# A change to a kernel

A Trainium2 kernel in Tile. Each change is traced through the code before it is run; then its result is given, and at the end why.

## The inputs

From the reference program:

~~~python
D_MODEL = 1024
BATCH = 1
SEQ = 256
DEPTH = 2
DEC_BATCH = 8
DEC_SEQ = 1
PAST_LEN = 256
PAGE_SIZE = 128
HEAD_DIM = 64
D_SB = D_MODEL // 2
D_RWKV = D_MODEL // 2
N_HEADS_SB = D_SB // HEAD_DIM
N_HEADS_RWKV = D_RWKV // HEAD_DIM
RANK_DECAY = D_MODEL // 16
RANK_ICLR = D_MODEL // 16
RANK_GATE = D_MODEL // 8
SB_COLS = 3 * D_SB
RWKV_SPLITS = [D_RWKV, 2 * D_RWKV, 3 * D_RWKV, 3 * D_RWKV + RANK_DECAY, 3 * D_RWKV + RANK_DECAY + RANK_ICLR]
RWKV_COLS = 3 * D_RWKV + RANK_DECAY + RANK_ICLR + RANK_GATE
IN_COLS = SB_COLS + RWKV_COLS
Q_BLOCK = 128
SB_BIAS_LO = -7.0
SB_BIAS_HI = -4.0
S5_GROUP = 16
S5_GROUPS = D_MODEL // S5_GROUP
S5_STATE = 64
D_FF = ((8 * D_MODEL // 3 + 127) // 128) * 128
N_EVEN = (DEPTH + 1) // 2
N_ODD = DEPTH // 2
DN_ALPHA = (2.0 * DEPTH) ** 0.25
DN_BETA = (8.0 * DEPTH) ** -0.25
LN_EPS = 1e-5
GN_EPS = 64e-5
kernel_name = 'hybrid_sb_rwkv7_s5_macaron_deepnorm_step'
_first_inputs = setup_inputs
_narrow_inputs = setup_inputs
~~~

The reference program's inputs, by name, type and shape:

~~~text
x_prompt: float32 [1, 256, 1024]
x_sample: float32 [8, 1, 1024]
cache_k_sb: float32 [1, 20, 128, 8, 64]
cache_v_sb: float32 [1, 20, 128, 8, 64]
page_table: int32 [8, 2]
state_wkv: float32 [1, 8, 8, 64, 64]
state_shift: float32 [1, 8, 1792]
state_s5: float32 [1, 8, 64, 64, 2]
ln_g: float32 [2, 3, 1024]
ln_b: float32 [2, 3, 1024]
ffn1_wg: float32 [2, 1024, 2816]
ffn1_wu: float32 [2, 1024, 2816]
ffn1_wd: float32 [2, 2816, 1024]
ffn2_wg: float32 [2, 1024, 2816]
ffn2_wu: float32 [2, 1024, 2816]
ffn2_wd: float32 [2, 2816, 1024]
w_in_even: float32 [1, 1024, 3328]
w_out_even: float32 [1, 1024, 1024]
sb_bias: float32 [1, 8]
mu_shift: float32 [1, 1792]
w0: float32 [1, 512]
w_w2: float32 [1, 64, 512]
a0: float32 [1, 512]
w_a2: float32 [1, 64, 512]
w_g2: float32 [1, 128, 512]
k_k: float32 [1, 512]
k_a: float32 [1, 512]
r_k: float32 [1, 8, 64]
gn_g: float32 [1, 512]
gn_b: float32 [1, 512]
lam_re: float32 [1, 64, 64]
lam_im: float32 [1, 64, 64]
log_dt: float32 [1, 64]
b_re: float32 [1, 64, 64, 16]
b_im: float32 [1, 64, 64, 16]
c_re: float32 [1, 64, 16, 64]
c_im: float32 [1, 64, 16, 64]
d_skip: float32 [1, 1024]
w_glu_out: float32 [1, 1024, 1024]
w_glu_gate: float32 [1, 1024, 1024]
~~~

## The kernel

This version passes the check below. Parts that the changes do not touch are left out, as marked.

~~~python
import math
from contextlib import ExitStack, contextmanager
import numpy as np
import concourse.bass as bass
import concourse.tile as tile
from concourse import mybir
F32 = mybir.dt.float32
F32R = mybir.dt.float32r
BF16 = mybir.dt.bfloat16
I32 = mybir.dt.int32
AF = mybir.ActivationFunctionType
ALU = mybir.AluOpType
AX = mybir.AxisListType
PSUM = bass.MemoryType.PSUM
DRAM = bass.MemoryType.DRAM
NP = 256
NB = 8
NT = NP + NB
NO = NT + 2
D = 1024
KD = 8
KF = 22
ALPHA = 4.0 ** 0.25
LN_EPS = 1e-5
GN_EPS = 64e-5
NEG = -1e30
EXP_LN = 6
PIO2 = (1.5703125, 0.00048375129699707031, 7.549789948768648e-08)
LN2 = (0.693359375, -2.12194440e-4)
BPC = 8
G1 = 3
# ... lines 32 to 39 stand in the diff
NVEC = 138
BURST = 4
C_ONES = 0
C_BONE = 128
C_GRAM = 256
C_ID = 384
C_TRI = 512
C_SEL = 640
C_ALL = 768
C_LVL = 896
C_SCAN = 1280
C_HEAD = C_SCAN + NT
C_DM = C_HEAD + 8
C_CEN = C_DM + 64
NCST = C_CEN + 128
def constants():
    c = np.zeros((128, NCST), np.float32)
    p = np.arange(128)[:, None]
    f = np.arange(128)[None, :]
    c[:, C_ONES:C_ONES + 128] = 1.0 / D
    c[:, C_BONE:C_BONE + 128] = (p // 64 == f // 64)
    t = f % 64
    c[:, C_GRAM:C_GRAM + 128] = np.where(f < 64, t > p % 64, t >= p % 64)
    c[:, C_ID:C_ID + 128] = (p == f)
    c[:, C_TRI:C_TRI + 128] = -1.0 * (p >= f)
    half, b, h = p // 64, (p // 8) % 8, p % 8
    g, m, bb = f // 32, (f % 32) // 8, f % 8
    c[:, C_SEL:C_SEL + 128] = (g % 2 == half) & (b == bb) & (h == 2 * m + g // 2)
    c[:, C_ALL:C_ALL + 128] = -1.0
    for i in range(6):
        w = 2 ** i
        t = np.arange(64)[None, :]
        s = p % 64
        c[:, C_LVL + 64 * i:C_LVL + 64 * i + 64] = ((t // w) % 2 == 1) & (s // w == t // w - 1)
    c[:, C_SCAN:C_SCAN + NT] = 1.0
    c[:, C_SCAN:C_SCAN + NP:64] = 0.0
    c[:, C_SCAN + NP:C_SCAN + NT] = 0.0
    c[:, C_HEAD:C_HEAD + 8] = (p % 32 == np.arange(8)[None, :])
    f = np.arange(64)[None, :]
    c[:, C_DM:C_DM + 64] = (p % 64 == f)
    f = np.arange(128)[None, :]
    c[:, C_CEN:C_CEN + 128] = (p == f) - (p // 64 == f // 64) / 64.0
    return c
def select():
    p, i, g = np.arange(128)[:, None, None], np.arange(4)[None, :, None], np.arange(32)[None, None, :]
    return (p == 4 * g + i).astype(np.float32)
def gu(layer, f, first):
    o = []
    if first:
        for k in range(KD):
            for m in range(G1):
                o += [(f + "_wg", layer, k, m), (f + "_wu", layer, k, m)]
    for m in range(G1 if first else 0, KF):
        o += [(f + "_wg", layer, k, m) for k in range(KD)]
        o += [(f + "_wu", layer, k, m) for k in range(KD)]
    o += [(f + "_wd", layer, k, m) for m in range(KD) for k in range(KF)]
# ... lines 96 to 102 stand in the diff
GG = 2
def odd_order():
    def glu(k, ms):
        return [(w, 0, k, m) for m in ms for w in ("w_glu_out", "w_glu_gate")]
    o = []
    for k in range(KD - 1):
        o += glu(k, range(GG))
    for k in range(KD - 1):
        o += glu(k, [GG])
    for k in range(KD - 1, KD):
        o += glu(k, range(GG + 1))
    for m in range(GG + 1, KD):
        o += [("w_glu_out", 0, k, m) for k in range(KD)]
        o += [("w_glu_gate", 0, k, m) for k in range(KD)]
    return o
def weight_order():
    return (gu(0, "ffn1", True) + even_order() + gu(0, "ffn2", True)
            + gu(1, "ffn1", True) + odd_order() + gu(1, "ffn2", True))
def chunks(n):
    at, sizes = [0], [2, 4] + [2 * G1] * (KD - 1)
    while at[-1] < n:
        at.append(min(n, at[-1] + (sizes.pop(0) if sizes else BPC)))
    return at
SPLIT = 3
BANKS = dict(A=2, B=3, C=1, D=2)
class Stream:
    def __init__(self, tc, dram, order, raw_p, w_p, ahead):
        self.tc, self.nc, self.dram, self.order = tc, tc.nc, dram, order
        self.raw_p, self.w_p, self.ahead = raw_p, w_p, ahead
        self.at = chunks(len(order))
        self.n = len(self.at) - 1
        self.cur = 0
        self.next_load = 0
        self.next_split = 0
        self.pos = 0
        self.tiles, self.raws = {}, []
        self.hold = False
        self.after = None
    def load(self, c):
        nc = self.nc
        w = (self.at[c + 1] - self.at[c]) * 128
        raw = self.raw_p.tile([128, BPC * 128], F32, tag="raw", name="raw")
        with ExitStack() as e:
            if self.after:
                e.enter_context(self.tc.issue_after(self.after.ins))
            nc.sync.dma_start(out=raw[:, :w], in_=self.dram[c, :, :w])
        self.raws.append(raw)
    def split(self, c):
        nc = self.nc
        raw = self.raws.pop(0)
        w = (self.at[c + 1] - self.at[c]) * 128
        wh = self.w_p.tile([128, BPC * 128], F32R, tag="wh", name="wh")
        wl = self.w_p.tile([128, BPC * 128], F32R, tag="wl", name="wl")
        nc.scalar.copy(wh[:, :w], raw[:, :w])
        nc.vector.tensor_tensor(out=wl[:, :w], in0=raw[:, :w], in1=wh[:, :w], op=ALU.subtract)
        self.tiles[c] = (wh, wl)
    def take(self, key):
        assert self.order[self.pos] == key, (self.order[self.pos], key)
        if self.pos == self.at[self.cur + 1]:
            self.cur += 1
        c, b = self.cur, self.pos - self.at[self.cur]
        while self.next_load < min(c + 1 + self.ahead, self.n):
            self.load(self.next_load)
            self.next_load += 1
        while self.next_split < min(c + 1 + SPLIT * (not self.hold), self.n):
            self.split(self.next_split)
            self.next_split += 1
        self.pos += 1
        if b == 0:
            self.tiles.pop(c - 1, None)
        wh, wl = self.tiles[c]
        return wh[:, b * 128:(b + 1) * 128], wl[:, b * 128:(b + 1) * 128]
class Trunk:
    def __init__(self, ctx, tc, a, order):
        self.tc, self.nc, self.a = tc, tc.nc, a
        nc = self.nc
        def pool(n, b, **k):
            return ctx.enter_context(tc.tile_pool(name=n, bufs=b, **k))
        self.const = pool("const", 1)
        self.xp = pool("xp", 1)
# ... lines 183 to 185 left out
        self.ws = Stream(tc, a["w"], order, pool("raw", 3), pool("w", 4), 3)
# ... lines 187 to 217 left out
    def banks(self, **groups):
        self.groups = {tag: list(g) for tag, g in groups.items()}
    def ps(self, shape, name, tag="mm"):
        g = self.groups[tag].pop(0)
        self.groups[tag].append(g)
        t = self.psum.tile([128, 512], F32, tag=g, name=name, bufs=BANKS[g])
        n = int(np.prod(shape[1:]))
        t = t[:shape[0], :n]
        if len(shape) == 3:
            t = t.rearrange("p (a b) -> p a b", b=shape[2])
        elif len(shape) == 4:
            t = t.rearrange("p (a b c) -> p a b c", b=shape[2], c=shape[3])
        return t
    def block(self, ps, key, xh, xl, start, stop, full=False):
        wh, wl = self.ws.take(key)
        mm = self.nc.tensor.matmul
# ... lines 234 to 236 left out
        mm(ps, lhsT=wh, rhs=xh, start=start, stop=False)
        mm(ps, lhsT=wh, rhs=xl, start=False, stop=False)
# ... lines 239 to 245 left out
    def advance(self):
        with self.tc.issue_after(self.last_v.ins):
            next(self.side, None)
    def new_r(self, ln, raw=True, tmp=None, pool=False):
        nc = self.nc
        self.r = self.xp.tile([128, KD, NT], F32, tag="r", name="r")
        self.raw = raw
        self.dk = tmp or (lambda: self.sp.tile([128, NT], F32, tag="h", name="dk"))
        self.add = (nc.gpsimd if pool else nc.vector).tensor_tensor
        if raw:
            self.rh = self.xp.tile([128, KD, NO], F32R, tag="rh", name="rh")
            self.rl = self.xp.tile([128, KD, NO], F32R, tag="rl", name="rl")
            s = slice(ln * 16, ln * 16 + 16)
            nc.gpsimd.tensor_copy(self.rh[:, :, NT:NO], self.gbh[:, s].rearrange("p (k t) -> p k t", t=2))
            nc.gpsimd.tensor_copy(self.rl[:, :, NT:NO], self.gbl[:, s].rearrange("p (k t) -> p k t", t=2))
        self.acc = self.sp.tile([128, NT], F32, tag="acc", name="acc", bufs=1)
        self.sq = self.sp.tile([128, NT], F32, tag="sq", name="sq", bufs=1)
    def put_r(self, ln, m, ps, base=None):
        nc = self.nc
        mm = nc.tensor.matmul
# ... lines 266 to 273 left out
        if self.raw:
            last = [nc.scalar.activation(self.rh[:, m, :NT], r, AF.Copy, scale=self.g(ln, m))]
# ... lines 276 to 279 left out
        if m == H - 1:
            mu = self.ps([128, NT], "mu", "ms")
            mm(mu, lhsT=self.ones, rhs=self.acc, start=True, stop=True)
            self.nmu = self.xp.tile([128, NT], F32, tag="mu", name="nmu")
            nc.scalar.activation(self.nmu, mu, AF.Copy, scale=-float(KD // H))
            nc.vector.scalar_tensor_tensor(out=self.acc, in0=self.nmu, scalar=float(H), in1=self.acc, op0=ALU.mult, op1=ALU.add)
        for k in () if m < H - 1 else range(H) if m < H else [m]:
# ... lines 287 to 289 left out
            last = [nc.scalar.activation(t, d, AF.Square)]
# ... lines 291 to 300 left out
        if self.raw:
            self.last_v = nc.vector.scalar_tensor_tensor(out=self.rl[:, m, :NT], in0=r, scalar=self.g(ln, m),
                                                         in1=self.rh[:, m, :NT], op0=ALU.mult, op1=ALU.subtract)
# ... lines 304 to 307 left out
    def stats(self):
# ... lines 309 to 311 left out
        nc.scalar.activation(d2, self.dl, AF.Square)
        self.rstd = self.xp.tile([128, NT], F32, tag="rstd", name="rstd")
        self.last_v = tt(out=self.rstd, in0=self.var, in1=d2, op=ALU.subtract)
        nc.scalar.activation(self.rstd, self.rstd, AF.Sqrt, bias=self.eps[:, 0:1])
# ... lines 316 to 324 left out
    def norm_block(self, ln, k, split=True):
        nc = self.nc
        nc.scalar.activation(self.xn[:, k, :], self.unit(k), AF.Identity, scale=self.g(ln, k), bias=self.b(ln, k))
# ... lines 328 to 337 left out
    def new_x(self, split=True):
        self.xn = self.xp.tile([128, KD, NT], F32, tag="xn", name="xn")
        if split:
            self.new_h()
    def new_h(self):
        self.xh = self.xp.tile([128, KD, NT], F32R, tag="xh", name="xh")
        self.xl = self.xp.tile([128, KD, NT], F32R, tag="xl", name="xl")
# ... lines 345 to 352 left out
    def ffn(self, layer, f, ln_in, ln_out, raw=True):
        nc = self.nc
        with ExitStack() as ctx:
# ... lines 356 to 361 left out
            ps = [self.ps([128, NO if raw_in else NT], f"raw{i}") for i in range(2 * G1)]
            xh, xl = (self.rh, self.rl) if raw_in else (self.xh, self.xl)
            for k in range(KD):
                if not raw_in:
                    self.split_block(k)
                for m in range(G1):
                    for i, w in enumerate(("_wg", "_wu")):
# ... lines 369 to 383 left out
            else:
                self.new_x()
                done = 0
                for m in range(G1):
# ... lines 388 to 390 left out
                    nc.scalar.activation(sg, tg, AF.Silu, bias=bg)
                    h = self.sp.tile([128, NT], F32, tag="h", name="h")
                    nc.vector.scalar_tensor_tensor(out=h, in0=tu, scalar=bu, in1=sg, op0=ALU.add, op1=ALU.mult)
                    nc.scalar.activation(hh[:, m, :], h, AF.Copy, scale=0.5)
# ... lines 395 to 410 left out
            self.new_r(ln_out, raw)
            for m in range(KD):
# ... lines 413 to 417 left out
                    self.advance()
                self.ws.hold = m == KD - 2
                if first and m == KD - 2:
                    for _ in self.side:
                        pass
            self.stats()
    def even(self, ln_in, ln_out):
        with ExitStack() as ctx:
            self.rw = ctx.enter_context(self.tc.tile_pool(name="rw", bufs=1))
            self._even(ctx, ln_in, ln_out)
    def tw(self, shape, name, bufs=None, tag=None, dt=F32):
        return self.rw.tile(shape, dt, tag=tag or name, name=name, bufs=bufs)
    def slot(self, shape, name, dt=F32):
        return self.rw.tile(shape, dt, tag="slot", name=name, bufs=11)
    def page(self, shape, name):
        return self.rw.tile(shape, F32, tag="pg", name=name, bufs=5)
    def tmp(self, shape, name):
        return self.rw.tile(shape, F32, tag="tmp", name=name, bufs=6)
    def in_proj(self, mb, ps, raw):
        nc, a = self.nc, self.a
        if raw:
            t, bias = self.fix(ps)
            src, kw = t, dict(bias=bias)
        else:
            src, kw = ps[:, :NT], {}
        if mb < WR:
            which, m = divmod(mb, 4)
            dst = (self.q_t, self.k_t, self.v_t)[which][:, m, :]
            nc.scalar.activation(dst, src, AF.Identity, scale=0.125 if which == 0 else 1.0, **kw)
            return
        i = mb - WR
        pb = self.tw([128, NT + 1], "pb", bufs=4)
        nc.gpsimd.memset(pb[:, 0:1], 0.0)
        nc.scalar.activation(pb[:, 1:], src, AF.Identity, **kw)
        nc.gpsimd.tensor_copy(self.sh_out[:, i, :], pb[:, NP:NP + 1 + NB])
        df = self.tw([128, NT], "df", tag="pb", bufs=4)
        nc.gpsimd.tensor_tensor(out=df[:, :NP], in0=pb[:, 0:NP], in1=pb[:, 1:NP + 1], op=ALU.subtract)
        nc.gpsimd.tensor_tensor(out=df[:, NP:], in0=self.sh_in[:, i, :], in1=pb[:, NP + 1:], op=ALU.subtract)
        if mb == WDA:
            dst = self.wda
        elif mb == WGD:
            dst = self.gd
        else:
            dst = getattr(self, {WR: "r_t", WKR: "kr_t", WVR: "vr_t"}[mb // 4 * 4])[:, mb % 4, :]
        nc.vector.scalar_tensor_tensor(out=dst, in0=df, scalar=self.v(V_MU, i), in1=pb[:, 1:], op0=ALU.mult, op1=ALU.add)
    def _even(self, ctx, ln_in, ln_out):
        nc, a, cst = self.nc, self.a, self.cst
        mm = nc.tensor.matmul
        raw = ln_in is not None
        bone = cst[:, C_BONE:C_BONE + 128]
        lora = [self.page([128, 512], f"lora{i}") for i in range(2)]
        g2 = self.tw([128, 512], "g2")
        for i in range(2):
            h, o = slice(64 * i, 64 * i + 64), slice(64 - 64 * i, 128 - 64 * i)
            nc.scalar.dma_start(out=lora[i][h], in_=a["lora"][h])
            nc.gpsimd.memset(lora[i][o], 0.0)
        nc.scalar.dma_start(out=g2, in_=a["g2"])
        self.sh_in = self.tw([128, 14, NB], "sh_in")
        nc.scalar.dma_start(out=self.sh_in, in_=a["shift"])
        self.sh_out = self.tw([128, 14, NB + 1], "sh_out")
        sbb = self.tw([128, 8], "sbb")
        nc.scalar.dma_start(out=sbb, in_=a["sb_bias"])
        pt = self.tw([128, 16], "pt", dt=I32)
        nc.scalar.dma_start(out=pt, in_=a["pages"].to_broadcast([128, 16]))
        iot = self.tw([128, 16], "iot", dt=I32)
        nc.gpsimd.iota(iot, pattern=[[0, 16]], base=0, channel_multiplier=1)
        idx = self.tw([128, 16], "idx", dt=I32)
        nc.gpsimd.tensor_scalar(out=idx, in0=pt, scalar1=128.0, scalar2=None, op0=ALU.mult)
        nc.gpsimd.tensor_tensor(out=idx, in0=idx, in1=iot, op=ALU.add)
        hv = self.tw([128, 16], "hv")
        nc.gpsimd.tensor_scalar(out=hv[:, 0:8], in0=self.vec[:, V_W0:V_W0 + 8], scalar1=0.5, scalar2=None, op0=ALU.mult)
        nc.gpsimd.tensor_scalar(out=hv[:, 8:12], in0=self.vec[:, V_KA:V_KA + 4], scalar1=0.5, scalar2=None, op0=ALU.mult)
        nc.gpsimd.tensor_scalar(out=hv[:, 12:16], in0=self.vec[:, V_KA:V_KA + 4], scalar1=-0.5, scalar2=1.0,
                                op0=ALU.mult, op1=ALU.add)
        idb = self.tw([128, 128], "idb", dt=BF16)
        nc.gpsimd.tensor_copy(idb, self.ident)
        nmb = self.tw([128, 256], "nmb", dt=BF16)
        nc.gpsimd.memset(nmb[:, 128:256], 0.0)
        nc.gpsimd.tensor_scalar(out=nmb[:, 0:128], in0=cst[:, C_TRI:C_TRI + 128], scalar1=-NEG, scalar2=None, op0=ALU.mult)
        self.wda = self.tmp([128, NT], "wda")
# ... lines 498 to 504 stand in the diff
        self.new_x()
        for i, mb in enumerate(FIRST_IN):
            self.in_proj(mb, ps[i], True)
# ... lines 508 to 513 stand in the diff
        self.r_t = self.slot([128, 4, NT], "r_t")
        for mb in NEXT_IN:
            next(prep, None)
            for _ in self.proj(mb):
# ... lines 518 to 528 stand in the diff
        side, samples, states = self.other_half(bone, sbb, idb, nmb), self.samples(sbb, idx), self.sample_rwkv()
        tokens = self.rwkv_tokens(bone)
        while self.stage < 1:
            next(side)
        self.last = [self.last_mm]
        for i, _ in enumerate(self.rwkv_inverse()):
            if self.stage < 3:
                next(side)
            if i < BURST:
                next(side)
            if i >= 4 and i % 3 == 2:
                next(tokens, None)
            if i > 5 and (i % 2 or i > 24):
                next(samples, None)
        while self.stage < 3:
            next(side)
        for _ in tokens:
            pass
        gate = self.rwkv_gate()
        for i, _ in enumerate(self.rwkv_chain(bone)):
            next(gate, None)
            next(side, None)
            next(side, None)
            if i in (0, 4, 7, 10, 13):
                next(states, None)
            next(samples, None)
            if i % 4 == 0:
                next(samples, None)
        for _ in states:
            next(side, None)
            next(samples, None)
        self.rwkv_out(3, bone)
        self.stage = 4
        for c in range(3):
            self.split_out(self.YT, 4, slice(c * 64, c * 64 + 64))
        self.split_out(self.YT, 4, slice(192, NT))
        for _ in samples:
            next(side, None)
        for _ in side:
            pass
        self.new_r(ln_out, tmp=lambda: self.tmp([128, NT], "dk"), pool=True)
        for m in range(KD):
            self.ws.hold = m == KD - 1
            ps = self.ps([128, NT], "po", ("mm", "rk")[m % 2])
            for k in range(4, 8):
                self.block(ps, ("w_out_even", 0, k, m), self.oh[:, k, :], self.ol[:, k, :], k == 4, k == 7)
            self.put_r(ln_out, m, ps, self.xn[:, m, :])
        self.stats()
# ... lines 577 to 588 stand in the diff
        self.stage = 3
        yield from self.attention(sbb, idb, nmb)
        for s in (slice(0, 128), slice(128, NP)):
            self.split_out(self.q_t, 0, s)
            yield
        while not self.sampled:
            yield
        self.split_out(self.q_t, 0, slice(NP, NT))
        while self.stage < 4:
            yield
        for m in range(KD):
            ps = self.ps([128, NT], "po", ("mm", "at")[m % 2])
            self.last = [self.gv] if m else []
            with self.behind():
                for k in range(4):
                    self.block(ps, ("w_out_even", 0, k, m), self.oh[:, k, :], self.ol[:, k, :], k == 0, k == 3)
            nc.vector.scalar_tensor_tensor(out=self.xn[:, m, :], in0=self.xn[:, m, :], scalar=ALPHA, in1=ps,
                                           op0=ALU.mult, op1=ALU.add)
            yield
    def samples(self, sbb, idx):
        self.sampled = False
        yield from self.sample_scores(sbb, idx)
        yield from self.sample_values(idx)
        self.sampled = True
    def proj(self, mb):
        ps = self.ps([128, NT], "pi")
        for k in range(KD):
            with self.behind():
                self.block(ps, ("w_in_even", 0, k, mb), self.xh[:, k, :], self.xl[:, k, :], k == 0, k == KD - 1)
            if k % 2 and k < KD - 1:
                yield
        self.in_proj(mb, ps, False)
        yield
    def load_exp_ln(self):
        return self.nc.scalar.add_instruction(mybir.InstLoadActFuncSet(
            act_func_set_id=EXP_LN, name=self.nc.get_next_instruction_name(), engine=mybir.EngineType.Activation, ins=[], outs=[]))
    def rwkv_first(self, lora, hv):
        nc = self.nc
        mm = nc.tensor.matmul
        wa = self.tmp([128, NT], "wa")
        nc.scalar.activation(wa[0:64], self.wda[0:64], AF.Tanh)
        nc.vector.tensor_copy(wa[64:128], self.wda[64:128])
        nc.scalar.activation(self.gd, self.gd, AF.Tanh, scale=0.5)
        nc.vector.tensor_scalar(out=self.gd, in0=self.gd, scalar1=0.5, scalar2=0.5, op0=ALU.mult, op1=ALU.add)
        self.lw, self.ti = self.slot([128, 4, NT], "lw"), self.slot([128, 4, NT], "ti")
        for m in range(4):
            pz = self.ps([128, NT], "pz", "rk")
            mm(pz, lhsT=lora[0][:, m * 128:m * 128 + 128], rhs=wa, start=True, stop=True)
            nc.scalar.activation(self.lw[:, m, :], pz, AF.Tanh, scale=0.5, bias=hv[:, m:m + 1])
            pa = self.ps([128, NT], "pa", "rk")
            mm(pa, lhsT=lora[1][:, m * 128:m * 128 + 128], rhs=wa, start=True, stop=True)
            last = nc.scalar.activation(self.ti[:, m, :], pa, AF.Tanh, scale=0.5, bias=hv[:, 4 + m:5 + m])
        with self.tc.issue_after(last.ins):
# ... lines 642 to 652 stand in the diff
        mm = nc.tensor.matmul
        E1 = self.slot([128, 4, 4, 65], "E1")
        En = self.slot([128, 4, NP], "En")
        nc.gpsimd.memset(E1[:, :, :, 0:1], 1.0)
        self.sv = sv = self.sp.tile([128, 4, 6, NB], F32, tag="h", name="sv")
        ar = self.xp.tile([128, 4, 4, 2, 64], F32, tag="rl", name="ar")
        self.AR = lambda m, h2, c: ar[h2 * 64:h2 * 64 + 64, m, c]
        self.K = K = self.slot([128, 4, NP], "K")
        self.B = B = self.slot([128, 4, NP], "B")
        self.eC = self.tw([128, 4, 4], "eC")
        scan_mask = cst[:, C_SCAN:C_SCAN + NT]
        c4 = lambda t: t.rearrange("p (c t) -> p c t", t=64)
        yield
        for m in range(4):
            kr, lw, ti = self.kr_t[:, m, :], self.lw[:, m, :], self.ti[:, m, :]
            sq = self.tmp([128, NT], "t0")
            nc.scalar.activation(sq, kr, AF.Square, scale=self.v(V_KK, m))
            pn = self.ps([128, NT], "pn", "rk")
            mm(pn, lhsT=bone, rhs=sq, start=True, stop=True)
            rn = self.tmp([128, NT], "t1")
            nc.vector.tensor_scalar(out=sq, in0=pn, scalar1=1e-24, scalar2=None, op0=ALU.max)
            self.rsqrt(rn, sq)
            kk = self.tmp([128, NT], "kk")
            nc.vector.scalar_tensor_tensor(out=kk, in0=kr, scalar=self.v(V_KK, m), in1=rn, op0=ALU.mult, op1=ALU.mult)
            nc.vector.tensor_scalar(out=lw, in0=lw, scalar1=1.0, scalar2=None, op0=ALU.add)
            cs = self.tmp([128, NT], "cs")
            nc.vector.tensor_tensor_scan(out=cs, data0=scan_mask, data1=lw, initial=0.0, op0=ALU.mult, op1=ALU.add)
            with self.tc.issue_after(self.tables.ins):
                nc.scalar.activation(E1[:, m, :, 1:65], c4(cs[:, :NP]), AF.Exp, scale=-CW)
                nc.scalar.copy(self.eC[:, m, :, None], E1[:, m, :, 64:65])
# ... lines 683 to 693 stand in the diff
            nc.gpsimd.tensor_tensor(out=K[:, m, :], in0=kf[:, :NP], in1=En[:, m, :], op=ALU.mult)
            for i, x in ((2, kf), (4, kk), (5, kki)):
                nc.gpsimd.tensor_copy(sv[:, m, i, :], x[:, NP:])
            yield
        for m in range(4):
            r = self.r_t[:, m, :]
            nc.vector.tensor_tensor(out=ar[:, m, :, 1, :], in0=c4(r[:, :NP]), in1=E1[:, m, :, 1:65], op=ALU.mult)
            nc.gpsimd.tensor_copy(sv[:, m, 0, :], r[:, NP:])
    def rwkv_tokens(self, bone):
        nc = self.nc
        self.GK = [self.slot([128, 8, 128], f"GK{i}") for i in range(2)]
        yield from self.gram(self.K, self.GK, "at")
        for src, name in ((self.B, "BT"), (self.K, "KT")):
            dst = self.slot([128, 16, 64], name)
            setattr(self, name, dst)
            yield from self.to_tokens(src, dst)
        while self.stage < 2:
            yield
        self.bon = self.slot([128, 4, NT], "bon")
        for m in range(4):
            vr = self.vr_t[:, m, :]
            nc.gpsimd.tensor_copy(self.sv[:, m, 3, :], vr[:, NP:])
            rk = self.tmp([128, NT], "t0")
            nc.vector.scalar_tensor_tensor(out=rk, in0=self.r_t[:, m, :], scalar=self.v(V_RK, m), in1=self.ti[:, m, :],
                                           op0=ALU.mult, op1=ALU.mult)
            pb = self.ps([128, NT], "pbn", "at")
            nc.tensor.matmul(pb, lhsT=bone, rhs=rk, start=True, stop=True)
            nc.vector.tensor_tensor(out=self.bon[:, m, :], in0=vr, in1=pb, op=ALU.mult)
        yield
        self.VT = self.slot([128, 16, 64], "VT")
        yield from self.to_tokens(self.vr_t, self.VT)
    def to_tokens(self, src, dst):
        nc = self.nc
        d = dst.rearrange("p (m x) j -> p m x j", m=4)
        for m2 in range(2):
            ps = self.ps([128, 4, 128], "tok", "at")
            for i in range(4):
                m, w = 2 * m2 + i // 2, i % 2
                nc.tensor.matmul(ps[:, i, :], lhsT=src[:, m, w * 128:w * 128 + 128], rhs=self.ident, is_transpose=True,
                                 start=True, stop=True)
            for h2 in range(2):
                for c2 in range(2):
                    o = d[h2 * 64:h2 * 64 + 64, 2 * m2:2 * m2 + 2, c2::2, :]
                    i = ps[c2 * 64:c2 * 64 + 64].rearrange("p (m w) j -> p m w j", m=2)[:, :, :, h2 * 64:h2 * 64 + 64]
                    nc.scalar.copy(o, i)
            yield
    def gram(self, x, out, banks):
        nc = self.nc
        gm = self.cst[:, C_GRAM:C_GRAM + 128]
        for q in range(4):
            ps = self.ps([128, 4, 128], "gram", banks)
            for c in range(4):
                for h2 in range(2):
                    h = slice(64 * h2, 64 * h2 + 64)
                    last = nc.tensor.matmul(ps[h, c, :], lhsT=x[h, q, c * 64:c * 64 + 64], rhs=self.AR(q, h2, c), start=True, stop=True)
            nc.vector.tensor_tensor(out=out[q // 2][:, q % 2 * 4:q % 2 * 4 + 4, :], in0=ps,
                                    in1=gm[:, None, :].to_broadcast([128, 4, 128]), op=ALU.mult)
            if banks == "rk":
                self.last[0] = last
            yield
    def rwkv_inverse(self):
        nc, cst = self.nc, self.cst
        mm = nc.tensor.matmul
        H = [slice(0, 64), slice(64, 128)]
        self.GB = GB = [self.slot([128, 8, 128], f"GB{i}") for i in range(2)]
        yield from self.gram(self.B, GB, "rk")
        i64 = cst[:, C_DM:C_DM + 64]
        ib = i64[:, None, :].to_broadcast([128, 8, 64])
        self.gate = self.slot([128, 4, NT], "X")
        X = self.gate.rearrange("p m t -> p (m t)")[:, :1024].rearrange("p (x j) -> p x j", j=64)
        XT = self.slot([128, 16, 64], "XT")
        S = [slice(0, 8), slice(8, 16)]
        def pairs(ps, lhsT, rhs):
            for j in range(8):
                for h in H:
                    self.last[0] = self.anchor = mm(ps[h, j, :], lhsT=lhsT(h, j), rhs=rhs(h, j), start=True, stop=True)
        for lv in range(6):
            lm = cst[:, None, C_LVL + 64 * lv:C_LVL + 64 * lv + 64].to_broadcast([128, 8, 64])
            P = {}
            for i, s in enumerate(S):
                NTl = self.tw([128, 8, 64], "ss", bufs=2)
                nc.vector.tensor_tensor(out=NTl, in0=GB[i][:, :, 0:64], in1=lm, op=ALU.mult)
                ps = self.ps([128, 8, 64], "pP", "rk")
# ... lines 777 to 786 left out
            for i, s in enumerate(S):
                if lv < 5:
                    ps = self.ps([128, 8, 64], "pX", "rk")
# ... lines 790 to 792 left out
                ps = self.ps([128, 8, 64], "pXT", "rk")
# ... lines 794 to 797 left out
    def rwkv_chain(self, bone):
        nc = self.nc
        mm = nc.tensor.matmul
        H = [slice(0, 64), slice(64, 128)]
        GB, GK, XT, BT, KT, VT = self.GB, self.GK, self.XT, self.BT, self.KT, self.VT
        self.YT = self.slot([128, 4, NT], "YT")
        S = None
        for c in range(4):
            gi = lambda G, m, h, w: G[m // 2][H[h], m % 2 * 4 + c, w * 64:w * 64 + 64]
            pw = self.ps([128, 4, 64], "pW", "rk")
            for m in range(4):
                for h2, h in enumerate(H):
                    self.last[0] = self.anchor = mm(pw[h, m, :], lhsT=gi(GK, m, h2, 0), rhs=VT[h, m * 4 + c, :], start=m == 0, stop=c == 0 and m == 3)
            if c:
                for m in range(4):
                    for h2, h in enumerate(H):
# ... lines 814 to 816 left out
            nc.scalar.activation(Wn, pw, AF.Copy, scale=-1.0)
            pu = self.ps([128, 4, 64], "pU", "rk")
# ... lines 819 to 824 left out
            psn = self.ps([128, 4, 64], "pS", "rk")
# ... lines 826 to 839 left out
            py = self.ps([128, 4, 64], "pY", "rk")
            for m in range(4):
                for h2, h in enumerate(H):
# ... lines 843 to 849 left out
            if c < 3:
                self.rwkv_out(c, bone)
        nc.sync.dma_start(out=self.a["p_wkv"], in_=S)
    def rwkv_gate(self):
        nc = self.nc
        for m in range(4):
            pg = self.ps([128, NT], "pgt", "at")
            nc.tensor.matmul(pg, lhsT=self.g2[:, m * 128:m * 128 + 128], rhs=self.gd, start=True, stop=True)
            nc.scalar.activation(self.gate[:, m, :], pg, AF.Copy, scale=self.v(V_GG, m))
# ... lines 859 to 861 left out
    def rwkv_out(self, c, bone):
        nc = self.nc
        mm = nc.tensor.matmul
# ... lines 865 to 867 left out
        t_ = lambda name: self.tmp([128, 4, n], name)
        yc = self.ps([128, 4, n], "pgm", "rk")
        mm(yc, lhsT=self.cst[:, C_CEN:C_CEN + 128], rhs=self.YT[:, :, s], start=True, stop=True)
        sq, o, x = t_("t0"), t_("t1"), t_("t2")
        nc.scalar.activation(sq, yc, AF.Square)
        h = t_("t3")
        nc.vector.tensor_tensor(out=h, in0=yc, in1=self.gate[:, :, s], op=ALU.mult)
        pv = self.ps([128, 4, n], "pgv", "rk")
        self.gv = mm(pv, lhsT=bone, rhs=sq, start=True, stop=True)
        with self.tc.issue_after(self.tables.ins):
            nc.scalar.activation(o, pv, AF.Ln, scale=1.0 / 64, bias=self.eps[:, 1:2])
            exp = nc.scalar.activation(o, o, AF.Exp, scale=-0.5)
        if last:
            self.table(AF.Sqrt, exp)
        nc.scalar.activation(x, pv, AF.Identity, scale=-0.5 / 64, bias=self.eps[:, 3:4])
        nc.scalar.activation(sq, o, AF.Square)
# ... lines 884 to 893 left out
    def attention(self, sbb, idb, nmb):
        nc, cst = self.nc, self.cst
        mm = nc.tensor.matmul
        tri = cst[:, C_TRI:C_TRI + 128]
        neg1 = cst[:, C_ALL:C_ALL + 128]
        vtok = self.vtok.rearrange("p a b -> p (a b)")[:, :1024].rearrange("p (w c) -> p w c", w=2)
        zb, sp = {}, {}
        att = lambda name: self.tw([128, 384], "att", bufs=6)
        def scores(h):
            m, H = h // 2, slice(h % 2 * 64, h % 2 * 64 + 64)
            z = self.ps([128, 384], "z", "at")
            mm(z[:, 0:256], lhsT=self.k_t[H, m, 0:128], rhs=self.q_t[H, m, 0:256], start=True, stop=False)
            mm(z[:, 0:256], lhsT=idb, rhs=nmb, start=False, stop=True)
            mm(z[:, 256:384], lhsT=self.k_t[H, m, 128:256], rhs=self.q_t[H, m, 128:256], start=True, stop=False)
            mm(z[:, 256:384], lhsT=idb, rhs=nmb[:, 0:128], start=False, stop=True)
            zb[h], sp[h] = att("zb"), att("sp")
            nc.scalar.activation(zb[h], z, AF.Identity, bias=sbb[:, h:h + 1])
            self.softplus(sp[h], zb[h])
        def weights(h):
            pc = self.ps([128, 384], "pcs", "at")
# ... lines 914 to 917 left out
        def values(h):
            m, H = h // 2, slice(h % 2 * 64, h % 2 * 64 + 64)
            po = self.ps([128, NP], "pov", "at")
            w = zb[h]
            mm(po[H, :], lhsT=vtok[:, 0, h * 64:h * 64 + 64], rhs=w[:, 0:256], start=True, stop=False)
            mm(po[H, 128:256], lhsT=vtok[:, 1, h * 64:h * 64 + 64], rhs=w[:, 256:384], start=False, stop=True)
            nc.scalar.copy(self.q_t[H, m, :NP], po[H])
        def tokens(m):
            ps = self.ps([128, 2, 128], "pvt", "at")
            for w in range(2):
                mm(ps[:, w, :], lhsT=self.v_t[:, m, w * 128:w * 128 + 128], rhs=self.ident, is_transpose=True, start=True, stop=True)
            nc.scalar.copy(vtok[:, :, m * 128:m * 128 + 128], ps)
        for h in range(10):
            m = h // 2
            if h in (0, 2, 4, 6):
                yield from self.proj(WV + m)
# ... lines 934 to 937 left out
            if h == 6:
                nc.sync.dma_start(out=self.a["kv_out"][:, 1], in_=self.v_t)
# ... lines 940 to 946 left out
    def softplus(self, o, z):
        nc = self.nc
        nc.scalar.activation(o, z, AF.Abs)
        nc.scalar.activation(o, o, AF.Exp, scale=-1.0)
        nc.scalar.activation(o, o, AF.Ln, bias=1.0)
        nc.vector.scalar_tensor_tensor(out=o, in0=z, scalar=0.0, in1=o, op0=ALU.max, op1=ALU.add)
    def sample_scores(self, sbb, idx):
        nc, cst, a = self.nc, self.cst, self.a
        mm = nc.tensor.matmul
        pq = self.ps([8, 512], "pq", "sa")
        for m in range(4):
            mm(pq[:, m * 128:m * 128 + 128], lhsT=self.q_t[:, m, NP:NT], rhs=self.ident, start=True, stop=True)
# ... lines 959 to 986 left out
    def sample_values(self, idx):
        nc, cst, a = self.nc, self.cst, self.a
        mm = nc.tensor.matmul
        z, sp = self.z_s, self.sp_s
        pc = self.ps([128, NB, 2, 8], "pc", "sa")
        mm(pc, lhsT=cst[:, C_TRI:C_TRI + 128], rhs=sp, start=True, stop=False)
# ... lines 993 to 1006 left out
        for g in range(2):
            for i in range(8):
                e = 8 * g + i
                if i == 0:
                    po = self.ps([128, 512], "pso", "sa")
# ... lines 1012 to 1024 left out
        pt = self.ps([128, 128], "pst", "sa")
        mm(pt, lhsT=oc.rearrange("p g d -> p (g d)"), rhs=self.ident, is_transpose=True, start=True, stop=True)
        for g in range(2):
            for h2 in range(2):
                i = pt[g * 64:g * 64 + 64, :].rearrange("p (b r) -> p r b", b=4)[:, h2:8:2, :]
                nc.vector.tensor_copy(self.q_t[h2 * 64:h2 * 64 + 64, :, NP + 4 * g:NP + 4 * g + 4], i)
    def sample_rwkv(self):
        nc, cst, a = self.nc, self.cst, self.a
        mm = nc.tensor.matmul
        pv = self.ps([48, 512], "psv", "rk")
# ... lines 1035 to 1049 left out
        sa = self.tw([128, 32], "ssa")
# ... lines 1051 to 1057 left out
        for h in range(4):
# ... lines 1059 to 1064 left out
            nc.vector.tensor_reduce(out=sa[:, s], in_=t, axis=AX.X, op=ALU.add)
# ... lines 1066 to 1070 left out
            nc.vector.tensor_tensor(out=t, in0=bi(sa), in1=bj(5), op=ALU.mult)
# ... lines 1072 to 1078 left out
        py = self.ps([128, 32], "psy", "rk")
# ... lines 1080 to 1108 left out
    def s5_first(self, scr):
        nc, a, cst = self.nc, self.a, self.cst
        mm = nc.tensor.matmul
# ... lines 1112 to 1121 left out
        def rint(o, x, scale):
            vs(out=o, in0=x, scalar1=scale, scalar2=None, op0=M)
# ... lines 1124 to 1278 left out
    def s5_second(self, pool, scr):
# ... lines 1280 to 1313 left out
        for s in range(Q // SR):
# ... lines 1315 to 1324 left out
            next(load)
            for lv in range(6):
# ... lines 1327 to 1331 left out
                if lv == 4:
                    yield
                    next(load)
# ... lines 1335 to 1379 left out
    def odd(self, ln_in, ln_out):
        nc, a = self.nc, self.a
        mm = nc.tensor.matmul
        Q = 32
        H = [slice(0, 64), slice(64, 128)]
        with ExitStack() as ctx:
# ... lines 1386 to 1404 left out
            for k in range(KD):
                t = self.unit(k)
                kw = dict(scale=self.g(ln_in, k), bias=self.b(ln_in, k))
                nc.scalar.activation(us[:, k, :, 8:72], t[:, :NP].rearrange("p (c j) -> p j c", j=4), AF.Identity, **kw)
                nc.scalar.activation(us[:, k, 0, 0:8], t[:, NP:], AF.Identity, **kw)
                if k == 0:
                    nc.scalar.activation(us[:, k, 3, 72:80], t[:, NP:], AF.Identity, **kw)
# ... lines 1412 to 1423 left out
            for k in range(KD):
                nc.scalar.activation(self.xn[:, k, :], self.r[:, k, :], AF.Identity, scale=self.g(ln_in, k), bias=self.b(ln_in, k))
# ... lines 1426 to 1474 left out
                py = self.ps([128, 4, 72], "py", "yb")
# ... lines 1476 to 1501 left out
            def gate_blocks(ks, ms):
                for k in ks:
                    for m in ms:
                        for i, w in enumerate(("w_glu_out", "w_glu_gate")):
# ... lines 1506 to 1508 left out
            def run(blocks):
                for _ in blocks:
                    pass
            def fill(n=1):
                nonlocal free
                n = min(n, free) if begun else 0
                for _ in range(n):
                    next(blocks)
# ... lines 1517 to 1538 left out
            self.new_r(ln_out, tmp=lambda: tl("dk", 72).rearrange("p q c -> p (q c)")[:, :NT])
            for m in range(KD):
# ... lines 1541 to 1548 left out
                tanh = nc.scalar.activation(t, pg, AF.Tanh, scale=0.5)
# ... lines 1550 to 1559 left out
def trunk(tc, a, order):
    nc = tc.nc
    with ExitStack() as ctx:
# ... lines 1563 to 1568 left out
        with tc.tile_pool(name="s5p", bufs=1) as keep:
            with tc.tile_pool(name="s5s", bufs=1) as scr:
# ... lines 1571 to 1573 left out
                for _ in t.side:
                    pass
# ... lines 1576 to 1589 left out
def _weights(inp, order):
    at = chunks(len(order))
    o = np.zeros((len(at) - 1, BPC, 128, 128), np.float32)
    c = 0
    v = {}
    for i, (name, layer, k, m) in enumerate(order):
# ... lines 1596 to 1598 left out
        c += i == at[c + 1]
        o[c, i - at[c]] = v[name][layer, k, :, m, :]
    return o.transpose(0, 2, 1, 3).reshape(len(at) - 1, 128, BPC * 128)
# ... lines 1602 to 1622 left out
def host_inputs(inp, order):
    x = np.concatenate([inp["x_prompt"][0], inp["x_sample"][:, 0]])
    state = inp["state_wkv"][0].reshape(8, 8, 2, 32, 64).transpose(2, 0, 1, 3, 4)
    ins = {
        "w": _weights(inp, order), "x": _columns(x), "cst": constants(), "sel": select(), "vec": _vectors(inp),
        "lora": np.concatenate([inp["w_w2"][0], inp["w_a2"][0]]), "g2": inp["w_g2"][0],
# ... lines 1629 to 1645 left out
def kernel(**inputs):
    import concourse.bacc as bacc
    from concourse.bass_utils import run_bass_kernel_spmd
# ... lines 1649 to 1660 left out
~~~

## The check

Each version is built for the chip and then run in the instruction-level simulator with its race detector on. The run must end, and the outputs must be finite and agree with the reference within bounds. A version can fail by a data race, a semaphore race, a deadlock, NaN or inf, wrong values, a read of memory that it has not written, or a refusal by the build. The simulator fills memory that was never written with NaN and refuses most reads of bytes that still belong to an earlier tile. Tile gives a tile its slot at its first write; tiles of one tag take their slots in the order in which the code first writes them, while other ready work may be reordered; a deadlock over slots is found when the kernel is built.

## Change 1, to the kernel above

~~~diff
--- before.py
+++ after.py
@@ -32,8 +32,9 @@
 CW = 0.5 * math.exp(-0.5)
 WQ, WK, WV, WR, WKR, WVR, WDA, WGD = 0, 4, 8, 12, 16, 20, 24, 25
 FIRST_IN = [WDA, WKR, WKR + 1, WKR + 2, WKR + 3, WGD]
-NEXT_IN = [WR + i for i in range(4)]
-LAST_IN = list(range(4)) + [WVR + i for i in range(4)] + list(range(4, 12))
+SOON_IN = [WQ, WQ + 1]
+NEXT_IN = [WR, WQ + 2, WR + 1, WQ + 3, WR + 2, WR + 3]
+LAST_IN = [WVR + i for i in range(4)] + list(range(4, 12))
 V_LN = 0
 V_MU = 96
 V_W0, V_A0, V_KK, V_KA, V_RK, V_GG, V_GB = (110 + 4 * i for i in range(7))
@@ -96,7 +97,7 @@
     return o
 def even_order():
     o = [("w_in_even", 0, k, m) for k in range(KD) for m in FIRST_IN]
-    o += [("w_in_even", 0, k, m) for m in NEXT_IN + LAST_IN for k in range(KD)]
+    o += [("w_in_even", 0, k, m) for m in SOON_IN + NEXT_IN + LAST_IN for k in range(KD)]
     o += [("w_out_even", 0, k, m) for m in range(KD) for k in range(4)]
     o += [("w_out_even", 0, k, m) for m in range(KD) for k in range(4, 8)]
     return o
@@ -498,7 +499,7 @@
         self.gd = self.sp.tile([128, NT], F32, tag="sg", name="gd")
         self.kr_t = self.slot([128, 4, NT], "kr_t")
         self.banks(mm="A", rk="B", sa="C", at="D", ms="D")
-        ps = [self.ps([128, NO], f"raw{i}", t) for i, t in enumerate(("rk", "rk", "rk", "at", "at", "mm"))]
+        ps = [self.ps([128, NO], f"raw{i}", t) for i, t in enumerate(("rk", "rk", "rk", "at", "at", "sa"))]
         for k in range(KD):
             for i, mb in enumerate(FIRST_IN):
                 self.block(ps[i], ("w_in_even", 0, k, mb), self.rh[:, k, :], self.rl[:, k, :], k == 0, k == KD - 1)
@@ -508,6 +509,14 @@
             if i == 1:
                 for k in range(KD):
                     self.norm_block(ln_in, k)
+        qk = self.xp.tile([128, 2, 4, NT], F32, tag="r", name="qk")
+        self.q_t, self.k_t = qk[:, 0], qk[:, 1]
+        vv = self.xp.tile([128, 2, 4, NO], F32, tag="rh", name="vv")
+        self.v_t = vv[:, 0, :, :NT]
+        self.vtok = vv[:, 1]
+        for mb in SOON_IN:
+            for _ in self.proj(mb):
+                pass
         self.rwkv_first(lora, hv)
         prep = self.rwkv_prep(hv, bone)
         next(prep)
@@ -518,11 +527,6 @@
                 pass
         for _ in prep:
             pass
-        qk = self.xp.tile([128, 2, 4, NT], F32, tag="r", name="qk")
-        self.q_t, self.k_t = qk[:, 0], qk[:, 1]
-        vv = self.xp.tile([128, 2, 4, NO], F32, tag="rh", name="vv")
-        self.v_t = vv[:, 0, :, :NT]
-        self.vtok = vv[:, 1]
         self.g2 = g2
         self.stage = 0
         self.last = []
@@ -577,12 +581,11 @@
     def other_half(self, bone, sbb, idb, nmb):
         nc, a = self.nc, self.a
         self.vr_t = self.slot([128, 4, NT], "vr_t")
-        for mb in LAST_IN[:4]:
+        for mb in LAST_IN[:8]:
             yield from self.proj(mb)
-        self.stage = 1
-        for mb in LAST_IN[4:12]:
-            yield from self.proj(mb)
-            if mb == LAST_IN[7]:
+            if mb == LAST_IN[1]:
+                self.stage = 1
+            if mb == LAST_IN[3]:
                 self.stage = 2
         nc.sync.dma_start(out=a["shift_out"], in_=self.sh_out)
         nc.sync.dma_start(out=a["kv_out"][:, 0], in_=self.k_t)
@@ -642,11 +645,12 @@
             self.tables = self.load_exp_ln()
     def rsqrt(self, o, x):
         nc = self.nc
+        s = self.tmp([128, NT], "t2")
         with self.tc.issue_after(self.tables.ins):
             nc.scalar.activation(o, x, AF.Ln)
             nc.scalar.activation(o, o, AF.Exp, scale=-0.5)
-        nc.vector.scalar_tensor_tensor(out=x, in0=x, scalar=-0.5, in1=o, op0=ALU.mult, op1=ALU.mult)
-        nc.vector.tensor_tensor(out=x, in0=x, in1=o, op=ALU.mult)
+            nc.scalar.activation(s, o, AF.Square)
+        nc.vector.scalar_tensor_tensor(out=x, in0=x, scalar=-0.5, in1=s, op0=ALU.mult, op1=ALU.mult)
         nc.vector.scalar_tensor_tensor(out=o, in0=x, scalar=1.5, in1=o, op0=ALU.add, op1=ALU.mult)
     def rwkv_prep(self, hv, bone):
         nc, cst = self.nc, self.cst
@@ -683,11 +687,10 @@
                 nc.scalar.activation(sv[:, m, 1, :], cs[:, NP:], AF.Exp, scale=-CW)
                 nc.scalar.activation(En[:, m, :], cs[:, :NP], AF.Exp, scale=CW)
             kki = self.tmp([128, NT], "kki")
-            nc.vector.tensor_scalar(out=kki, in0=ti, scalar1=0.5, scalar2=0.5, op0=ALU.mult, op1=ALU.add)
+            nc.scalar.activation(kki, ti, AF.Copy, scale=0.5, bias=0.5)
             nc.vector.tensor_tensor(out=kki, in0=kki, in1=kk, op=ALU.mult)
             kf = ti
-            nc.vector.tensor_scalar(out=kf, in0=ti, scalar1=hv[:, 8 + m:9 + m], scalar2=hv[:, 12 + m:13 + m],
-                                    op0=ALU.mult, op1=ALU.add)
+            nc.scalar.activation(kf, ti, AF.Identity, scale=hv[:, 8 + m:9 + m], bias=hv[:, 12 + m:13 + m])
             nc.vector.tensor_tensor(out=kf, in0=kf, in1=kr, op=ALU.mult)
             nc.vector.tensor_tensor(out=ar[:, m, :, 0, :], in0=c4(kk[:, :NP]), in1=E1[:, m, :, 0:64], op=ALU.mult)
             nc.vector.tensor_tensor(out=B[:, m, :], in0=kki[:, :NP], in1=En[:, m, :], op=ALU.mult)
~~~

### Trace

1. The diff, hunk by hunk.
- Lists: q blocks 0 and 1 become `SOON_IN`; `NEXT_IN` grows from four entries to six, with r and q mixed; `LAST_IN` shrinks from 16 to 12.
- `even_order`: the weight order becomes SOON + NEXT + LAST.
- `_even`, raw projections: raw5 moves from tag "mm" (bank group A) to "sa" (C).
- `_even`, allocation: `qk` (tag "r") and `vv` (tag "rh") are created earlier, and `self.proj` runs for `SOON_IN` before `rwkv_first`.
- `other_half`: it walks `LAST_IN[:8]`; stage 1 is set after the second vr block and stage 2 after the fourth.
- `rsqrt`: a new tmp tile `s` holds Square(o), and one multiply goes.
- `rwkv_prep`: `kki` and `kf` move from VectorE to ScalarE.

2. Does the weight stream stay aligned? The count is 6 + 2 + 6 + 12 = 26 column blocks. Before, it was 6 + 4 + 16 = 26. Takes run over FIRST, then SOON (0, 1), then NEXT (12, 2, 13, 3, 14, 15), then `LAST_IN[:8]` = 20..23, 4..7. The attention then takes `self.proj(WV + m)` = 8..11. Each `proj` takes k = 0..7 for one mb, which is how `even_order` lists them. The assert in `take` holds.

3. PSUM. The six raw tiles take B three times (bufs 3), D twice (bufs 2) and C once (bufs 1). [128, 266] fp32 is 1064 bytes, inside one 2 KiB bank. Group A's two buffers are then free for the SOON "pi" tiles. C is next used by `pq` in `sample_scores`, after `in_proj` has consumed raw5. Nothing holds C across that. Closed.

4. Early `qk` and `vv`. Both come from `xp`, one buffer each. `qk` is first written by the WQ projection. The old "r" tile is read by `norm_block` through `unit(k)`, whose body is left out. Those calls are made at `if i == 1`, before the SOON loop. The old "rh" is read by the raw `block` calls, also earlier. `vv` takes its slot only at its first write, in the v projections. `xh` and `xl`, which `proj` reads, are produced in the `norm_block` calls or the left-out lines beside them; the later `NEXT_IN` projections need the same tiles, and nothing printed between the two places writes them. The body of `behind` is left out, but no printed line between the SOON and NEXT places changes `self.last`.

5. The new tmp tile. One trip of `rwkv_prep` now makes sq, rn, s, kk, cs and kki, six tiles against bufs=6. When kki is first written, sq, rn and s have no reader left in program order; kk and cs may be live. No tile of a trip is read after its yield. No cycle shows. Numerically x becomes -0.5·x·o² and o becomes (x + 1.5)·o, as before. With x at least 1e-24, o is near 1e12 and s near 1e24, both finite.

6. Operands moved to ScalarE. `AF.Copy` takes immediates 0.5 and 0.5. `AF.Identity` takes `hv[:, 8 + m:9 + m]` as scale and `hv[:, 12 + m:13 + m]` as bias, each [128, 1]. The Trainium skill's page "ScalarE: Activation LUTs" states out = func(scale·in + bias), with scale and bias immediate or per-partition pointers, so the values are the old ones. kki reads ti before kf overwrites it, and both are now on ScalarE in that order, with Tile tracking the overlap. Closed.

7. The prep generator against the longer `NEXT_IN`. The driver is `next(prep)` once, then:
`for mb in NEXT_IN:` / `next(prep, None)` / `for _ in self.proj(mb):` / `pass`, and after it `for _ in prep:` / `pass`.
The generator has one bare `yield` before its loop, one `yield` at the end of each m, and then a tail:
`r = self.r_t[:, m, :]`, `nc.vector.tensor_tensor(out=ar[:, m, :, 1, :], in0=c4(r[:, :NP]), ...)` and `nc.gpsimd.tensor_copy(sv[:, m, 0, :], r[:, NP:])` for m = 0..3.
Does the tail still come after every r projection? By hand:
- the first `next(prep)` stops at the bare yield;
- trip 1: m=0, then WR writes r_t[:, 0];
- trip 2: m=1, then WQ+2;
- trip 3: m=2, then WR+1 writes r_t[:, 1];
- trip 4: m=3, stops at its yield, then WQ+3;
- trip 5: `next(prep, None)` resumes past the last yield, runs the whole tail for m = 0..3 and ends; only then does WR+2 write r_t[:, 2];
- trip 6: prep is exhausted, and WR+3 writes r_t[:, 3].
Before the change there were four trips, so the tail ran only in the `for _ in prep` after all four r projections. That no longer holds.

8. Is there any other writer of r_t[:, 2] and r_t[:, 3] before trip 5? `self.r_t = self.slot([128, 4, NT], "r_t")` is a fresh tile made just before the loop. Its writer is the last line of `in_proj`, with `mb % 4` as the index: 12 gives 0, 13 gives 1, 14 gives 2, 15 gives 3. `FIRST_IN` holds no WR block and nothing memsets the tile. So the tail's m=2 and m=3 reads find no producer, on VectorE and on gpsimd. Tile orders a read behind writes already traced, and here the write is traced after the read. It becomes a write that must wait for the read, so reordering cannot repair it. This is certain on every schedule.

9. What do those bytes hold? The tile has its slot from WR's write. Its halves for m = 2 and 3 hold either what an earlier tile in that SBUF region left, whose read the simulator refuses, or never-written NaN. The region's earlier use cannot be formed from the printed lines, since the pools of the preceding `ffn` are partly left out. In both cases the access is a read of bytes this tile has not written. If it were let through, stale data or NaN would go into `ar` and the gram matrices.

10. The remaining place: stages. Stage 1 comes after two vr projections. Samples read `q_t`, whose four blocks are all projected by the end of NEXT. `rwkv_tokens` waits for stage 2, set after WVR+3, before it reads `vr_t`. The first write of vr_t now precedes GB0. At that point r_t, ti, K and B are the other live slots, since kr_t, lw, E1 and En have no reader after prep; GB0 and GB1 bring the count to 7 of 11. No new cycle comes from this order. `kv_out[:, 0]` is still issued after the k blocks.

11. Weighing. The weight order, the banks, the tmp count, the ScalarE operands and the stages close. The fault of steps 7 and 8 stands: the tail of `rwkv_prep` runs one trip after m=3, with two of the four r blocks still unwritten. The build has no evident reason to refuse it. The forecast is that the simulator stops at the m=2 read of `self.r_t` as a read of unwritten or foreign bytes; NaN in the results is the less likely form of the same fault.

Verdict before the run: it reads memory that it has not written, or goes out of bounds (chance of passing: 3 in 100).

### Result

The version read memory that it had not written, or went out of bounds.

~~~text
RuntimeError: Attempt to read data for sbuf tensor r_t_3445 (id: 519) accessed memory that's potentially conflicting with
  - gx7_973 (line 1224, 
~~~

## Trying a fix

Steps 7 and 8 found this fault. `r_t_3445` (id 519) is the `self.r_t` slot read too early; `gx7_973`, line 1224, names the earlier tile, so step 9's foreign-bytes form occurred. The message is cut there. The repair must keep prep's tail behind all `NEXT_IN` projections.

~~~diff
--- before.py
+++ after.py
@@ -522,6 +522,7 @@
         next(prep)
         self.r_t = self.slot([128, 4, NT], "r_t")
-        for mb in NEXT_IN:
-            next(prep, None)
+        for i, mb in enumerate(NEXT_IN):
+            if i < 4:
+                next(prep, None)
             for _ in self.proj(mb):
                 pass
~~~

Trips 1 to 4 run m = 0 to 3 of `rwkv_prep`; trips 5 and 6 only project WR+2 and WR+3. The drain loop then runs the tail with all four r blocks written. The weight order and the q and r mixing stay, and no tile is added. The remaining risk is a hidden slot cycle or order fault from the earlier `vr_t`, the sixth tmp tile or the earlier stages; the printed lines show none. Chance of passing: 88 in 100.

The patched version passed the check.

The run confirms that the driver's guard removes the early read and that no second fault shows in the check; the patched version was not run on a chip. The patch cures the fault: the tail again follows all four r projections. It gives up nothing of the change but the tail's place before WR+2. Two yields before the tail in `rwkv_prep` would be another place to mend.

## Why change 1 failed

The rule is Tile's dependency tracking, which goes by the order in which the code is traced: it orders a read only behind writes already traced. Before the change, `NEXT_IN` had four entries, so the tail of `rwkv_prep` ran in the later `for _ in prep`, behind all four r projections. By the code a chip would also be harmed, since stale bytes would enter `ar` and `sv` (not run).

The trace in hindsight. Steps 7 and 8 decided it and hold: the hand count of generator resumptions against the projections placed the tail before `r_t[:, 2]` and `r_t[:, 3]` are written. Step 9 left open whether the bytes held an earlier tile's data or NaN; the run settled that as the former. Step 4 rested partly on the left-out bodies of `norm_block` and `behind`, and step 10 on left-out readers. The pass of the patched version, which keeps the early `qk` and `vv`, the new tmp tile and the stages, shows no checker fault there; it settles nothing about a chip.

To carry over. When a list that paces a generator gets longer, count the `next` calls against the `yield`s and check that the code after each `yield`, the last one included, still follows every write it reads.
